# A change to a kernel

A Trainium2 kernel in raw Bass. Each change is traced through the code before it is run; then its result is given, and at the end why.

## The inputs

From the reference program:

~~~python
D_MODEL = 1024
BATCH = 1
SEQ = 512
DEPTH = 1
CHUNK = 64
HEAD_DIM = 64
N_HEADS_A = 8
N_HEADS_B = 8
WIDTH_A = N_HEADS_A * HEAD_DIM
WIDTH_B = N_HEADS_B * HEAD_DIM
Q_BLOCK = 128
LEFT_CHUNKS = 8
BAND_CHUNKS = LEFT_CHUNKS + 1
BAND = BAND_CHUNKS * CHUNK
REL_CLIP = 128
N_REL = 2 * REL_CLIP + 1
D_FF = 2816
EPS = 1e-6
N_MOD = 9
FORGET_BIAS_CENTER = 3.0
NEG_INF = -1e30
IN_SIZES = (WIDTH_A, WIDTH_A, WIDTH_A, N_HEADS_A, WIDTH_B, WIDTH_B, WIDTH_B, D_MODEL, D_MODEL)
IN_COLS = sum(IN_SIZES)
kernel_name = "hybrid_fox_chunkrel_macaron_block"
_drawn_inputs = setup_inputs
def setup_inputs(seed: int = 0) -> dict:
    key = jax.random.key(seed)
    ks = jax.random.split(key, 24)
    nrm = lambda k, shape, s: jax.random.normal(k, shape, jnp.float32) * s
    L, D = DEPTH, D_MODEL
    return {
        "x": nrm(ks[0], (BATCH, SEQ, D), 1.0),
        "c": nrm(ks[1], (BATCH, D), 1.0),
        "ada_w": nrm(ks[2], (L, D, N_MOD * D), 0.5 * D ** -0.5),
        "ada_b": nrm(ks[3], (L, N_MOD * D), 0.02),
        "norm_ffn1": 1.0 + nrm(ks[4], (L, D), 0.05),
        "ffn1_w_gate": nrm(ks[5], (L, D, D_FF), D ** -0.5),
        "ffn1_w_up": nrm(ks[6], (L, D, D_FF), D ** -0.5),
        "ffn1_w_down": nrm(ks[7], (L, D_FF, D), D_FF ** -0.5),
        "norm_mix": 1.0 + nrm(ks[8], (L, D), 0.05),
        "mix_w_in": nrm(ks[9], (L, D, IN_COLS), D ** -0.5),
        "forget_b": FORGET_BIAS_CENTER + nrm(ks[10], (L, N_HEADS_A), 0.1),
        "branch_gate_b": nrm(ks[11], (L, 2 * D), 0.02),
        "rel_bias": nrm(ks[12], (L, N_HEADS_B, N_REL), 0.5),
        "branch_w_a": nrm(ks[13], (L, WIDTH_A, D), WIDTH_A ** -0.5),
        "branch_w_b": nrm(ks[14], (L, WIDTH_B, D), WIDTH_B ** -0.5),
        "mix_w_out": nrm(ks[15], (L, D, D), D ** -0.5),
        "norm_ffn2": 1.0 + nrm(ks[16], (L, D), 0.05),
        "ffn2_w_gate": nrm(ks[17], (L, D, D_FF), D ** -0.5),
        "ffn2_w_up": nrm(ks[18], (L, D, D_FF), D ** -0.5),
        "ffn2_w_down": nrm(ks[19], (L, D_FF, D), D_FF ** -0.5),
        "final_norm": 1.0 + nrm(ks[20], (D,), 0.05),
    }
def setup_inputs(seed=0):
    import zlib
    import numpy as np
    out = dict(_drawn_inputs(seed))
    spreads = {}
    factors = {'ada_b': 4.029,
     'norm_ffn1': 7.643,
     'norm_mix': 8.0,
     'forget_b': 64.0,
     'branch_gate_b': 50.826,
     'rel_bias': 5.314,
     'norm_ffn2': 7.763}
    for name, (base, spread) in spreads.items():
        noise = np.random.default_rng([zlib.crc32(name.encode()), seed]).standard_normal(out[name].shape)
        drawn = base * np.exp(spread * noise) if base else spread * noise
        out[name] = __import__('jax').numpy.asarray(drawn.astype(out[name].dtype))
    for name, factor in factors.items():
        out[name] = (out[name] * factor).astype(out[name].dtype)
    return out
~~~

## The kernel

This version passes the check below. Parts that the changes do not touch are left out, as marked.

~~~python
from contextlib import ExitStack
import concourse.bass as bass
from concourse import mybir
ALU = mybir.AluOpType
ACT = mybir.ActivationFunctionType
F32 = mybir.dt.float32
F32R = mybir.dt.float32r
BF16 = mybir.dt.bfloat16
ds = bass.ds
P = 128
EPS = 1e-6
NEG_INF = -1e30
BIG = 3.0e38
def hybrid_block(nc, x, c, ada_w, ada_b, norm_ffn1, ffn1_w_gate, ffn1_w_up, ffn1_w_down,
# ... lines 15 to 17 left out
    DT = D // P
    TT = SEQ // P
    FF = ffn1_w_gate.shape[2]
    FT = FF // P
# ... lines 22 to 29 left out
    UT = 8
# ... lines 31 to 37 left out
    U_FA = U_DN1 + 3 * DT
    U_MIX = [U_FA + 1, 0]
# ... lines 40 to 64 left out
    ADA0, ADA1, ADA2 = 4, FT // 2 - 1, DT // 2
# ... lines 66 to 71 left out
    N_LAST = ADA2 * AC2 // P
# ... lines 73 to 75 left out
    assert (ADA0 + ADA1) * AC + ADA2 * AC2 == N_MOD * D
    ctx = ExitStack()
    with ctx:
# ... lines 79 to 125 left out
            adac2 = sb("adac2", [P, ADA2, AC2], stack=in_ffn)
# ... lines 127 to 151 left out
            bias = sb("bias", [P, 2, SEQ], stack=in_mix)
# ... lines 153 to 159 left out
        modrows = prm_in[0:ADA1 * AC // P, :]
# ... lines 161 to 179 left out
        mod_d = nc.dram_tensor("mod_d", [1, ADA1 * AC], F32, kind="Internal").ap()
# ... lines 181 to 208 left out
        ada_step = sem("ada_step")
# ... lines 210 to 212 left out
        ada_sum = sem("ada_sum")
# ... lines 214 to 248 left out
        bias_in = sem("bias_in")
# ... lines 250 to 258 left out
        biased = sem("biased")
# ... lines 260 to 293 left out
        HOME = {U_FA - 3: (pair_of(hH, 6), pair_of(hL, 6)), U_FA - 2: (pair_of(hH, 4), pair_of(hL, 4)),
                U_FA + 2: (wH_y[1][:, :], wL_y[1][:, :]), U_FA + 3: (ptH[:, :UT * P], ptL[:, :UT * P]),
# ... lines 296 to 313 left out
        def sp_ffn(sp, w_gate, w_up, w_down, u_gu, u_dn, ada):
# ... lines 315 to 324 left out
            with sp.Fori(0, DT // 2) as i:
                for k in range(6):
                    k0, n = PARTS[k % 3]
                    sp_load(sp, u_dn, 6, i, k, tiles_of(w_down, ds(i * 2 * P + (k // 3) * P, P), n, k0))
                    if ada and k < 2:
                        sp_ada(sp, ADA1, i, k, i * AC2 + (ADA0 + ADA1) * AC, AC2)
# ... lines 331 to 354 left out
        def _(sp):
# ... lines 356 to 379 left out
            sp_load(sp, U_FA, 0, 0, 0, tiles_of(mix_w_in, slice(OFF_F, OFF_F + P)))
# ... lines 381 to 396 left out
        @block.gpsimd
        def _(pool):
            pool.wait_ge(consts_v, 3)
            nc.gpsimd.affine_select(out=ident[:, :], in_=ident[:, :], compare_op=ALU.not_equal, fill=1.0, base=0,
                                    pattern=[[-1, P]], channel_multiplier=1).then_inc(ident_made, 1)
            def first_rows(b):
                pool.wait_ge(adas_in[b][0], 32)
                nc.gpsimd.tensor_scalar(adasp[:, b, :], adas[:, b, 0, :], csilu[:, 0:1], None, ALU.mult).then_inc(adasp_step, 1)
                for k in range(1, ROWS_P):
                    scaled = sqx[:, 0:AC] if k % 2 else sqx[:, AC:]
                    pool.wait_ge(adasp_step, (b * ROWS_P + k) * 2 - 1 - b)
                    nc.gpsimd.tensor_scalar(scaled, adas[:, b, k, :], csilu[:, k:k + 1], None, ALU.mult).then_inc(adasp_step, 1)
                    pool.wait_ge(adasp_step, (b * ROWS_P + k) * 2 - b)
                    nc.gpsimd.tensor_tensor(adasp[:, b, :], scaled, adasp[:, b, :], ALU.add).then_inc(adasp_step, 1)
            def relative_table():
                pool.wait_ge(unit_done, 2)
                pool.dma_start(rel[:, :], rel_bias[0, :, :]).then_inc(rel_in, 16)
                pool.wait_ge(rel_in, 16)
                half = SEQ + P - (N_REL - 1)
                nc.gpsimd.tensor_copy(relx[:, :half], rel[:, N_REL - 1:N_REL].to_broadcast([HB, half])).then_inc(relx_done, 1)
                nc.gpsimd.tensor_copy(relx[:, half:], rel[:, N_REL - 1:0:-1]).then_inc(relx_done, 1)
                pool.wait_ge(relx_done, 2)
                pool.dma_start(relx_d, relx[:, :]).then_inc(relx_out, 16)
                pool.wait_ge(relx_out, 16)
                pool.dma_start(rels_d[:, :, 0:SEQ + 7], bass.AP(relx_d.tensor, P - 7, [[SEQ + P, HB], [-8, 16], [1, SEQ + 7]])
                               ).then_inc(rels_out, 16)
                pool.wait_ge(rels_out, 16)
            def relative_biases(i):
                skewed = bass.AP(rels_d.tensor, 2 * i * 16 * (SEQ + 8) + 7, [[SEQ + 8, 32], [-1, 8], [1, SEQ]])
                pool.dma_start(relb_d[2 * i:2 * i + 2, :, :].rearrange("h (a b) s -> (h a) b s", b=8), skewed).then_inc(relb_out, 16)
            def biases_b(i):
                pool.wait_ge(biased, 8 * i + START)
                pool.dma_start(bias[:, :, :], relb_d.rearrange("h p s -> p h s")[:, 2 * i:2 * i + 2, :]).then_inc(bias_in, 16)
                pool.wait_ge(bias_in, 16 * (i + 1))
                late = bias[:, :, SEQ - P // 2:]
                nc.gpsimd.affine_select(out=late, in_=late, compare_op=ALU.is_ge, fill=NEG_INF, base=-P // 2,
                                        pattern=[[0, 2], [0, P // 2]], channel_multiplier=1).then_inc(bias_masked, 1)
            def biases_a(i):
                if i:
                    pool.wait_ge(biased, 8 * (PAIRS + i) + START)
                for t in T_ORDER:
                    w = P * (t + 1)
                    pool.dma_start(biasA[:, :, T_OFF[t]:T_OFF[t] + w],
                                   negF_d[2 * i:2 * i + 2, 0:w].partition_broadcast(P)).then_inc(biasA_in, 16)
                pool.wait_ge(biasA_in, 16 * TT * (i + 1))
                for t in T_ORDER:
                    own = biasA[:, :, T_OFF[t] + P * t:T_OFF[t] + P * (t + 1)]
                    nc.gpsimd.affine_select(out=own, in_=own, compare_op=ALU.is_ge, fill=NEG_INF, base=0,
                                            pattern=[[0, 2], [-1, P]], channel_multiplier=1).then_inc(biasA_masked, 1)
            pool.wait_ge(ssq_x, TT)
            for n in range(N_NORMS):
                ts = HALF_T[(n - 1) % 2] if n else slice(0, TT)
                pool.wait_ge(ms_done, n + 1)
                nc.gpsimd.tensor_tensor(nrm[:, 1, ts], nrm[:, 0, ts], mhalf[:, ts], ALU.pow).then_inc(pow_done, 1)
                if n == 0:
                    for b in range(ADA0):
                        first_rows(b)
                    pool.wait_ge(pow_done, 1)
                    def row_out(i):
                        pool.wait_ge(mod_done, i + 1 + START)
                        pool.dma_start(mod_d[:, ds(i * AC, AC)], modrow).then_inc(modrow_out, 16)
                    row_out(0)
                    relative_table()
                    for i in range(PAIRS):
                        relative_biases(i)
                        row_out(i + 1)
                    with pool.Fori(PAIRS + 1, ADA1) as i:
                        row_out(i)
                    pool.wait_ge(modrow_out, 16 * ADA1)
                    pool.dma_start(modrows, mod_d.rearrange("a (r n) -> (a r) n", n=P)).then_inc(modrows_in, 16)
                if n == 2:
# ... lines 468 to 473 stand in the diff
                    pool.dma_start(negF_d, fgate[:, 5, :]).then_inc(negF_out, 16)
                    pool.wait_ge(negF_out, 16)
                    pool.wait_ge(unit_done, U_FA + 3)
                    biases_a(0)
                    biases_b(2)
                    biases_b(3)
                    for i in range(1, PAIRS):
                        biases_a(i)
        @block.scalar
        def _(act):
            def wait_apart(s, v):
                act.wait_ge(s, v)
            def prep(base, stride, i, k, n=UT):
                u = base + k
                if u >= U_END:
                    return
                s = u % 2
                act.wait_ge(raw_in[s], landed(base, stride, i, k))
                if u >= 2:
                    act.wait_ge(unit_done, u - 1 + i * stride)
                nc.scalar.activation(wH[s][:, :n * P], raw[s][:, :n * P], ACT.Copy).then_inc(hi_done, 1)
            def first_prep(u, units):
                r, h, _, landed_in = first_slot(u if u < N_FIRST else u - N_FIRST)
                act.wait_ge(landed_in, 16 if u < N_FIRST else 32)
                if units:
                    act.wait_ge(unit_done, units)
                nc.scalar.activation(h[:, :], r[:, :], ACT.Copy).then_inc(hi_done, 1)
            def prep_home(u, units):
                act.wait_ge(raw_in[u % 2], landed(u, 0, 0, 0))
                act.wait_ge(unit_done, units)
                nc.scalar.activation(home(u)[0], raw[u % 2][:, :], ACT.Copy).then_inc(hi_done, 1)
            def normed():
                for d in range(DT):
                    if d == 2:
                        for u in (2, 3):
                            first_prep(u, 0)
                    act.wait_ge(tmp_done, d + 1)
                    nc.scalar.activation(hH[:, d, :], tmp[:, d % 2, :], ACT.Identity,
                                         bias=mod[:, M_SH[0] + d:M_SH[0] + d + 1]).then_inc(hH_done, 1)
            def half_high(n, e, tiles):
                for d in tiles:
                    act.wait_ge(tmp_done, (2 * n - 1 + e) * DT + d + 1)
                    nc.scalar.activation(hH[:, d, HALF[e]], tmp[:, d % 2, HALF[e]], ACT.Identity,
                                         bias=mod[:, M_SH[n] + d:M_SH[n] + d + 1]).then_inc(hH_done, 1)
            def half_square(m, d, e, nth):
                act.wait_ge(xh_done[m], nth)
                nc.scalar.activation(tmp[:, d % 2, HALF[e]], xT[:, d, HALF[e]], ACT.Square).then_inc(sqh_done[m], 1)
            def gate_up(n, u0, ada):
                def silu(i, k):
                    act.wait_ge(prod_done[n][k // 2], i + START)
                    act.wait_ge(unit_done, i * 4 + u0 + k + 1)
                    nc.scalar.activation(sg[:, k // 2, :], bank[:, k, :], ACT.Silu).then_inc(silu_done[n][k // 2], 1)
                def hi(i, j):
                    wait_apart(prod_done[n][j], i + 1 + START)
                    nc.scalar.activation(actH[:, ds(i * 2 + j, 1), :], pr[:, j:j + 1, :], ACT.Copy).then_inc(actH_done[n], 1)
                for j in range(2):
                    if ada:
                        first_prep(N_FIRST + j, j + 1)
                    else:
                        prep_home(u0 + N_FIRST + j, u0 + (1, N_FIRST)[j])
                    silu(0, 2 * j)
                for j in range(2):
                    hi(0, j)
                with act.Fori(1, FT // 2) as i:
                    for k in range(4):
                        if ada and k == 3:
                            act.wait_ge(ada_step, i * DT)
                            nc.scalar.activation(adacH[:, :], adac[:, :], ACT.Copy).then_inc(ada_hi, 1)
                        prep(u0, 4, i, k + 2)
                        if k % 2 == 0:
                            silu(i, k)
                        else:
                            hi(i, k // 2)
            def squares(m, j, i):
                act.wait_ge(ssqa_done[m], i * 2 + j + START)
                wait_apart(x_done[m][j], i + 1 + START)
                nc.scalar.activation(tmp[:, j:j + 1, :], xT[:, ds(i * 2 + j, 1), :], ACT.Square).then_inc(sq_done[m], 1)
            def down(n, m, u0):
                def body(i):
                    for k in range(6):
                        prep(u0, 6, i, k + 2, PARTS[(k + 2) % 3][1])
                        if k % 3 == 2:
                            squares(m, k // 3, i)
                            if n == 1:
                                t = ds(i * 2 + k // 3, 1)
                                nc.scalar.activation(xg[:, t, :], xT[:, t, :], ACT.Copy,
                                                     scale=prm[:, ds(i * 2 + (C_NF + k // 3), 1)]).then_inc(xg_done, 1)
                with act.Fori(0, DT // 2 - 1) as i:
                    body(i)
            def last_down(m, u0):
                i, u7 = DT // 2 - 1, u0 + 3 * DT - 3
                prep(u0, 6, i, 2, PARTS[2][1])
                prep_home(u7, u0)
                prep_home(u7 + 1, u0)
                squares(m, 0, i)
                if m == 2:
                    last_scaled(DT - 2, slice(0, SEQ))
                act.wait_ge(raw_in[(u7 + 2) % 2], landed(u7 + 2, 0, 0, 0))
                act.wait_ge(unit_done, u7 - 1)
                nc.scalar.activation(home(u7 + 2)[0][:, :PARTS[2][1] * P], raw[(u7 + 2) % 2][:, :PARTS[2][1] * P],
                                     ACT.Copy).then_inc(hi_done, 1)
                if m == 0:
                    prep_home(U_FA, u7)
                act.wait_ge(ssqa_done[m], DT - 2 + START)
                half_square(m, DT - 1, 0, 1)
            def last_scaled(t, cols):
                nc.scalar.activation(xg[:, t, cols], xT[:, t, cols], ACT.Copy,
                                     scale=prm[:, C_NF + t:C_NF + t + 1]).then_inc(xg_done, 1)
            def to_out():
                for e in range(2):
                    if e:
                        half_square(2, DT - 1, e, e + 1)
                    last_scaled(DT - 1, HALF[e])
                    act.wait_ge(newton, 3 * (N_NORMS - 1 + e))
                    for t in range(e * TT // 2, (e + 1) * TT // 2):
                        act.wait_ge(yt_done[0], t + 1)
                        nc.scalar.activation(y_row(t)[:, :SEQ], bank[:, Y_BANK[0][t], :], ACT.Copy,
                                             scale=nrm[:, 4, t:t + 1]).then_inc(y_ready[0], 1)
                act.wait_ge(y_ready[0], TT)
# ... lines 593 to 607 stand in the diff
                act.wait_ge(yH_ready, DT)
                prep_home(U_OUT + 6, U_OUT)
                prep_home(U_OUT + 7, U_OUT)
                squares(1, 0, i)
                prep_home(U_GU2, U_OUT + 5)
                act.wait_ge(ssqa_done[1], 4 + START)
                half_square(1, 5, 0, 1)
                act.wait_ge(ssqa_done[1], 5 + START)
                half_square(1, 6, 0, 2)
                prep_home(U_GU2 + 1, U_OUT)
                act.wait_ge(ssqh_done, 1)
                half_square(1, 7, 0, 3)
                prep_home(U_GU2 + 2, U_OUT)
                half_square(1, 5, 1, 4)
                half_high(2, 0, range(0, 2))
                half_square(1, 6, 1, 5)
                half_high(2, 0, range(2, 4))
                act.wait_ge(ssqh_done, 3)
                half_square(1, 7, 1, 6)
                prep_home(U_GU2 + 3, U_OUT + 6)
                half_high(2, 0, range(4, DT))
                half_high(2, 1, range(DT))
            def forget_exp():
                act.wait_ge(fa_act, 1)
                nc.scalar.activation(fgate[:, 1, :], fgate[:, 0, :], ACT.Exp, scale=-1.0).then_inc(fa_act, 1)
            def forget_logs():
                act.wait_ge(fa_act, 2)
                nc.scalar.activation(fgate[:, 2, :], fgate[:, 1, :], ACT.Ln, bias=1.0).then_inc(fa_act, 1)
                act.wait_ge(fa_act, 3)
                nc.scalar.activation(fgate[:, 4, :], fgate[:, 2, :], ACT.Exp, scale=-1.0).then_inc(fa_act, 1)
            def pairs(br):
                u0 = U_MIX[br]
                def body(i, first=False):
                    for pp in range(2):
                        g = i * 2 + (4 * br + pp)
                        k0 = 5 * pp
                        made = first and pp == 0
                        for k, dst, sc in ((0, qHH, SCALE), (1, kHL, 1.0)):
                            if not made:
                                prep(u0, 10, i, k0 + k + 2)
                            act.wait_ge(s_done, g * 8 + START)
                            act.wait_ge(unit_done, i * 10 + u0 + k0 + k + 1)
                            for other in range(2 - k):
                                for h in range(2):
                                    nc.scalar.activation(dst[head_rows(h ^ other), h, :], bank[head_rows(h), k, :], ACT.Copy,
                                                         scale=sc).then_inc(qhi, 1)
                        if made:
                            forget_exp()
                            prep(u0, 10, i, k0 + 3)
                        act.wait_ge(unit_done, i * 10 + u0 + k0 + 3)
                        nc.scalar.activation(vT[:, :], bank[:, B_V if made else 0, :], ACT.Copy).then_inc(v_copied, 1)
                        if made:
                            forget_logs()
                        prep(u0, 10, i, k0 + 4)
                        for h in range(2):
                            for n, t in enumerate(T_ORDER):
                                w = P * (t + 1)
                                act.wait_ge(biased, g * 8 + (4 * h + n + 1) + START)
                                nc.scalar.activation(prob[:, h, T_OFF[t]:T_OFF[t] + w], prob[:, h, T_OFF[t]:T_OFF[t] + w],
                                                     ACT.Exp, scale=-1.0, bias=negmax[:, h, t:t + 1],
                                                     accum_out=rowsum[:, h, t:t + 1]).then_inc(exp_done, 1)
                            if h == 0:
                                act.wait_ge(v_turned, g + 1)
                                for e in range(2):
                                    nc.scalar.activation(vHL[:, e, :, head_rows(e)], turned_v(e), ACT.Copy).then_inc(vhi, 1)
                        def gate(n):
                            wait_apart(unit_done, i * 10 + u0 + k0 + 4 + n)
                            col = i * 4 + C_GB + ORDER[br] * DT + 2 * pp + n
                            nc.scalar.activation(gbuf[:, ds(i * 4 + 2 * pp + n, 1), :], bank[:, n:n + 1, :], ACT.Identity,
                                                 bias=prm[:, ds(col, 1)]).then_inc(d_free[n], 1)
                        def turned_hi(h):
# ... lines 679 to 745 left out
            act.wait_ge(unit_done, U_FA + 1)
# ... lines 747 to 762 left out
        def _(dve):
# ... lines 764 to 789 left out
            def ada_row(i):
                dve.wait_ge(ada_sum, i)
# ... lines 792 to 861 left out
            def half_tiles(n, e, d):
                q = 2 * n - 1 + e
                for t in (d, d + 1):
                    scaled(n, q, t, HALF[e], B_BC[e])
                for t in (d, d + 1):
                    low(n, q, t, HALF[e])
            def prep_home(u, n=UT):
                dve.wait_ge(hi_done, u + 1)
                h, l = home(u)
                V.tensor_tensor(l[:, :n * P], raw[u % 2][:, :n * P], f32(h[:, :n * P]), ALU.subtract).then_inc(lo_done, 1)
# ... lines 872 to 914 left out
            def gate_up(n, u0, ada):
# ... lines 916 to 940 left out
                for j in range(2):
                    if ada:
                        first_prep(N_FIRST + j)
                    else:
                        prep_home(u0 + N_FIRST + j)
                    product(0, j)
                for j in range(2):
                    lo(0, j)
                if ada:
                    body(1)
                with dve.Fori(1 + int(ada), FT // 2) as i:
                    body(i)
            def residual(m, j, i, b, u):
                dve.wait_ge(unit_done, u)
                V.scalar_tensor_tensor(out=xT[:, ds(i * 2 + j, 1), :], in0=bank[:, b:b + 1, :],
                                       scalar=gres[:, m, ds(i * 2 + j, 1)], in1=xT[:, ds(i * 2 + j, 1), :],
                                       op0=ALU.mult, op1=ALU.add).then_inc(x_done[m][j], 1)
            def add_squares(m, j, i):
                if isinstance(i, int) and 2 * i + j == DT - 1:
                    return
                dve.wait_ge(sq_done[m], i * 2 + j + 1)
                dve.wait_ge(ssqa_done[m], i * 2 + j + START)
                V.tensor_tensor(ssqa[:, :], ssqa[:, :], tmp[:, j, :], ALU.add).then_inc(ssqa_done[m], 1)
            def down(n, m, u0, ada):
                def columns():
                    c0, c1 = ADA0 * AC // P, (ADA0 + ADA1) * AC // P
                    dve.wait_ge(ada_sum, ADA1 + 1)
                    V.tensor_tensor(mod[:, c0:c1], bank[:, B_ADA, 0:c1 - c0], prm[:, C_AB + c0:C_AB + c1], ALU.add).then_inc(mod_done, 1)
                    dve.wait_ge(mod_done, ADA1 + 1 + START)
                    V.tensor_scalar(gres[:, 0, :], mod[:, M_G[0]:M_G[0] + DT], 0.5, None, ALU.mult).then_inc(cols_done, 1)
                    scale_columns(1, C_NM)
                    V.tensor_copy(gres[:, 1, :], mod[:, M_G[1]:M_G[1] + DT]).then_inc(cols_done, 1)
                    dve.wait_ge(cols_done, 3)
                def body(i):
                    for k in range(6):
                        if ada and isinstance(i, int) and i == 0 and k == 2:
                            columns()
                        if k % 3 == 2:
                            residual(m, k // 3, i, 5 + k // 3, i * 6 + u0 + k + 1)
                        prep(u0, 6, i, k + 2, PARTS[(k + 2) % 3][1])
                        if k % 3 == 2:
                            add_squares(m, k // 3, i)
                        if ada and k in (1, 3):
                            ada_rows(ADA1, i, range(4 * (k // 2), 4 * (k // 2) + 4), AC2, adac2[:, ds(i, 1), :])
                if ada:
                    body(0)
                with dve.Fori(int(ada), DT // 2 - 1) as i:
                    body(i)
            def last_down(m, u0):
                i, u7 = DT // 2 - 1, u0 + 3 * DT - 3
                def ada_half(q):
                    ada_rows(ADA1, i, range(4 * q, 4 * q + 4), AC2, adac2[:, i:i + 1, :])
                prep(u0, 6, i, 2, PARTS[2][1])
                prep_home(u7)
                if m == 0:
                    ada_half(0)
                prep_home(u7 + 1)
                residual(m, 0, i, 5, u7)
                add_squares(m, 0, i)
                prep_home(u7 + 2, PARTS[2][1])
                if m == 0:
                    prep_home(U_FA)
                    ada_half(1)
                half_residual(m, DT - 1, 0, 1, B_DOWN[0])
            def to_out():
                for e in range(2):
                    if e:
                        half_residual(2, DT - 1, e, U_END, B_DOWN[e])
                    mean_squares(N_NORMS - 2 + e, HALF_T[e])
                    rstd(N_NORMS - 2 + e, HALF_T[e])
                    for t in range(e * TT // 2, (e + 1) * TT // 2):
                        dve.wait_ge(yt_done[1], t + 1)
                        V.tensor_scalar(y_row(t)[:, SEQ:], bank[:, Y_BANK[1][t], :], nrm[:, 4, t:t + 1], None,
                                        ALU.mult).then_inc(y_ready[1], 1)
            def to_mix():
                mean_squares(1, HALF_T[0])
                diagonals(1, HALF_T[0])
                prep_home(U_FA + 1)
# ... lines 1019 to 1032 stand in the diff
            def to_ffn():
                i = DT // 2 - 2
                prep_home(U_OUT + 6)
                residual(1, 0, i, 0, U_OUT + 5)
                prep_home(U_OUT + 7)
                add_squares(1, 0, i)
                half_residual(1, 5, 0, 1, B_OUT[0][0])
                half_add(5, 0, 1)
                prep_home(U_GU2)
                half_residual(1, 6, 0, 2, B_OUT[0][1])
                half_add(6, 0, 2)
                half_residual(1, 7, 0, 3, B_OUT[0][2])
                prep_home(U_GU2 + 1)
                mean_squares(3, HALF_T[0])
                prep_home(U_GU2 + 2)
                half_residual(1, 5, 1, U_OUT + 6, B_OUT[1][0])
                diagonals(3, HALF_T[0])
                half_add(5, 1, 4)
                dve.wait_ge(gs_done, 2)
                dve.wait_ge(bc_done, 4)
                half_tiles(2, 0, 0)
                half_residual(1, 6, 1, U_OUT + 7, B_OUT[1][1])
                half_add(6, 1, 5)
                half_tiles(2, 0, 2)
                half_residual(1, 7, 1, U_OUT + 8, B_OUT[1][2])
                prep_home(U_GU2 + 3)
                half_tiles(2, 0, 4)
                mean_squares(4, HALF_T[1])
                half_tiles(2, 0, 6)
                diagonals(4, HALF_T[1])
                dve.wait_ge(bc_done, 5)
                for d in range(0, DT, 2):
                    half_tiles(2, 1, d)
            def forget_sums():
                z = fgate
                dve.wait_ge(fa_act, 2)
                V.tensor_scalar(z[:, 0, :], z[:, 1, :], 1.0, -1.0, ALU.add, ALU.add).then_inc(fa_sem, 1)
                dve.wait_ge(fa_sem, 2)
                V.tensor_tensor(z[:, 5, :], z[:, 1, :], z[:, 0, :], ALU.subtract).then_inc(fa_sem, 1)
                dve.wait_ge(fa_act, 3)
                dve.wait_ge(d_free[0], 3)
                dve.wait_ge(fa_sem, 3)
                V.tensor_tensor(z[:, 0, :], z[:, 2, :], z[:, 3, :], ALU.add).then_inc(fa_sem, 1)
                dve.wait_ge(fa_act, 4)
                V.tensor_tensor(z[:, 5, :], z[:, 5, :], z[:, 4, :], ALU.mult).then_inc(fa_sem, 1)
                dve.wait_ge(fa_sem, 5)
                V.tensor_tensor(z[:, 0, :], z[:, 0, :], z[:, 5, :], ALU.add).then_inc(fa_sem, 1)
                dve.wait_ge(fa_sem, 6)
                V.tensor_tensor_scan(z[:, 5, :], ones[0:HA, 0:1].to_broadcast([HA, SEQ]), z[:, 0, :], 0.0,
                                     ALU.mult, ALU.add).then_inc(negF_done, 1)
            def pairs(br):
                u0 = U_MIX[br]
                def body(i, first=False):
                    for pp in range(2):
                        g = i * 2 + (4 * br + pp)
                        k0 = 5 * pp
                        made = first and pp == 0
                        if made:
                            dve.wait_ge(qL_zeroed, 1)
                        else:
                            prep(u0, 10, i, k0 + 2)
                        for h in range(2):
                            dve.wait_ge(qhi, g * 6 + 4)
                            V.scalar_tensor_tensor(out=qL[head_rows(h), h, :], in0=bank[head_rows(h), 0, :], scalar=SCALE,
                                                   in1=f32(qHH[head_rows(h), h, :]), op0=ALU.mult, op1=ALU.subtract).then_inc(d_free[0], 1)
                        for h in range(2):
                            dve.wait_ge(qhi, g * 6 + 5 + h)
                            V.tensor_tensor(kHL[head_rows(1 - h), h, :], bank[head_rows(h), 1, :], f32(kHL[head_rows(h), h, :]),
                                            ALU.subtract).then_inc(d_free[1], 1)
                        prep(u0, 10, i, k0 + 3)
                        prep(u0, 10, i, k0 + 4)
                        def biased_scores(h):
# ... lines 1105 to 1210 left out
            dve.wait_ge(ada_sum, ADA1 + 2)
            V.tensor_tensor(mod[:, N_MOD * DT - N_LAST:], bank[:, B_LAST, 0:N_LAST],
                            prm[:, C_AB + N_MOD * DT - N_LAST:C_AB + N_MOD * DT], ALU.add).then_inc(mod_done, 1)
            dve.wait_ge(mod_done, ADA1 + 2 + START)
# ... lines 1215 to 1236 left out
        def _(pe):
# ... lines 1238 to 1302 left out
            def part(u, b, tiles, q, e):
                pe.wait_ge(lo_done, u + 1 + FREE)
                wh, wl = home(u)
                for t in tiles:
                    pe.wait_ge(hL_done, q * DT + t + 1)
                    cols = slice(t * P, (t + 1) * P)
                    ins = three(bank[:, b, HALF[e]], (wh[:, cols], wl[:, cols]), (hH[:, t, HALF[e]], hL[:, t, HALF[e]]),
                                t == 0, t == DT - 1)
                return ins
            def half_squares(m, e, q):
                if m != 1:
                    pe.wait_ge(ssqa_done[m], DT - 1 + START)
                else:
                    pe.wait_ge(ssqh_done, 2 * e + 2)
                if e:
                    pe.wait_ge(ms_done, q)
                ts = range(e * TT // 2, (e + 1) * TT // 2)
                for t in ts:
                    T.matmul(bank[:, B_SSQ, t:t + 1], ssqa[:, t * P:(t + 1) * P], ones[:, 0:1], start=t == ts[0], stop=False)
                pe.wait_ge(sqh_done[m], (e + 1) * (1, 3, 1)[m])
                for t in ts:
                    ins = T.matmul(bank[:, B_SSQ, t:t + 1], tmp[:, 1, t * P:(t + 1) * P], ones[:, 0:1], start=False, stop=t == ts[-1])
                ins.then_inc(ssq_ps, 1)
# ... lines 1326 to 1330 left out
            def ada_sums(i):
# ... lines 1332 to 1334 left out
                T.matmul(bank[0:1, B_ADA, :], onesr[:, 0:1], adacL[:, :], start=False, stop=True).then_inc(ada_sum, 1)
            def last_sums(cols):
                pe.wait_ge(ada_step, DT * (ADA1 + ADA2))
                for n in cols:
                    b, e = n // (AC2 // P), n % (AC2 // P)
                    ins = T.matmul(bank[:, B_LAST, n:n + 1], adac2[:, b, e * P:(e + 1) * P], ones[:, 0:1], start=True, stop=True)
                return ins
# ... lines 1342 to 1348 left out
                ins.then_inc(bc_done, 1)
            def gate_up(n, u0, ada):
                def body(i, k0):
                    for k in range(k0, 4):
                        pe.wait_ge((silu_done, prod_done)[k % 2][n][k // 2], i + START)
                        h_unit(i * 4 + u0 + k, (u0 + k) % 2, bank[:, k, :]).then_inc(unit_done, 1)
                    if ada:
                        ada_sums(i)
                if ada:
                    first_units()
                with pe.Fori(1, FT // 2) as i:
                    body(i, 0)
            def down(n, m, u0, ada):
                def body(i):
                    for k in range(6):
                        k0, cnt = PARTS[k % 3]
                        j = k // 3
                        if k % 3 == 0:
                            pe.wait_ge(x_done[m][j], i + START)
                        pe.wait_ge(actL_done[n], k0 + cnt + START)
                        u = i * 6 + u0 + k
                        pe.wait_ge(lo_done, u + 1 + FREE)
                        for q in range(cnt):
                            f = k0 + q
                            ins = three(bank[:, 5 + j, :], tile((u0 + k) % 2, q), (actH[:, f, :], actL[:, f, :]),
                                        f == 0, f == FT - 1)
                        ins.then_inc(unit_done, 1)
                        if ada and isinstance(i, int) and k == 1:
                            pe.wait_ge(modrows_in, 16)
                            pe.wait_ge(mod_done, ADA1 + START)
                            rows = ADA1 * AC // P
                            T.transpose(bank[:, B_ADA, :rows], modrows, ident[:rows, :rows]).then_inc(ada_sum, 1)
                if ada:
                    body(0)
                with pe.Fori(int(ada), DT // 2 - 1) as i:
                    body(i)
            def last_down(m, u0):
                i, u6, u7 = DT // 2 - 1, u0 + 3 * DT - 6, u0 + 3 * DT - 3
                q = (1, 3, N_NORMS - 2)[m]
                pe.wait_ge(x_done[m][0], i + START)
                for k in range(3):
                    k0, cnt = PARTS[k]
                    pe.wait_ge(lo_done, u6 + k + 1 + FREE)
                    for n in range(cnt):
                        ins = three(bank[:, 5, :], tile((u6 + k) % 2, n), (actH[:, k0 + n, :], actL[:, k0 + n, :]),
                                    k0 + n == 0, k0 + n == FT - 1)
                    ins.then_inc(unit_done, 1)
                def some(k, tiles, e, start, stop):
                    wh, wl = home(u7 + k)
                    for n in tiles:
                        f = PARTS[k][0] + n
                        cols = slice(n * P, (n + 1) * P)
                        ins = three(bank[:, B_DOWN[e], HALF[e]], (wh[:, cols], wl[:, cols]), (actH[:, f, HALF[e]], actL[:, f, HALF[e]]),
                                    start and n == tiles[0], stop and n == tiles[-1])
                    return ins
                pe.wait_ge(x_done[m][1], i + START)
                for k in range(3):
                    pe.wait_ge(lo_done, u7 + k + 1 + FREE)
                    ins = some(k, range(PARTS[k][1]), 0, k == 0, k == 2)
                ins.then_inc(half_done[m], 1)
                pe.wait_ge(x_done[m][0], i + 1 + START)
                some(2, range(0, 3), 1, True, False)
                half_squares(m, 0, q)
                some(2, range(3, 6), 1, False, False).then_inc(unit_done, 1)
                if m == 2:
                    for t in range(TT // 2):
                        turned_out(0, t, range(4))
                    for t in range(TT // 2):
                        turned_out(1, t, range(4))
                some(1, range(UT), 1, False, False).then_inc(unit_done, 1)
                if m == 0:
                    half_spread(1, 0)
# ... lines 1421 to 1440 stand in the diff
                for ub in (f, q, k):
                    part(*ub, range(4, DT), 2, 1).then_inc(unit_done, 1)
                pe.wait_ge(lo_done, U_FA + 4 + FREE)
                wh, wl = home(U_FA + 3)
                for t in range(DT):
                    cols = slice(t * P, (t + 1) * P)
                    ins = three(bank[:, B_V, :], (wh[:, cols], wl[:, cols]), (hH[:, t, :], hL[:, t, :]), t == 0, t == DT - 1)
                ins.then_inc(unit_done, 1)
            def to_ffn():
                u4 = U_OUT + 4
                pe.wait_ge(x_done[1][0], 2 + START)
                h_unit(u4, u4 % 2, bank[:, 0, :]).then_inc(unit_done, 1)
                def some(n, tiles, e):
                    wh, wl = home(u4 + 1 + n)
                    for t in tiles:
                        cols = slice(t * P, (t + 1) * P)
                        ins = three(bank[:, B_OUT[e][n], HALF[e]], (wh[:, cols], wl[:, cols]), (hH[:, t, HALF[e]], hL[:, t, HALF[e]]),
                                    t == 0, t == DT - 1)
                    return ins
                pe.wait_ge(x_done[1][1], 2 + START)
                for n in range(3):
                    pe.wait_ge(lo_done, u4 + n + 2 + FREE)
                    some(n, range(DT), 0).then_inc(half_done[1], 1)
                some(0, range(0, 4), 1)
                half_squares(1, 0, 3)
                some(0, range(4, DT), 1).then_inc(unit_done, 1)
                some(1, range(0, 4), 1)
                half_spread(3, 0)
                some(1, range(4, DT), 1).then_inc(unit_done, 1)
                pe.wait_ge(xh_done[1], 4)
                some(2, range(DT), 1).then_inc(unit_done, 1)
                def units(us, tiles, e):
                    for u in us:
                        ins = part(U_GU2 + u, u, tiles, 3 + e, e)
                        if e and tiles[-1] == DT - 1:
                            ins.then_inc(unit_done, 1)
                units((0, 1, 2), (0, 1), 0)
                units((0, 1, 2), (2, 3), 0)
                half_squares(1, 1, 4)
                units((0, 1, 2), (4, 5), 0)
                units((3,), range(0, 6), 0)
                half_spread(4, 1)
                units(range(N_FIRST), (6, 7), 0)
                for t in (0, 2):
                    units(range(N_FIRST), (t, t + 1), 1)
                for u in range(N_FIRST):
                    units((u,), range(4, DT), 1)
            def turned_out(e, t, qs):
                for q in qs:
                    pe.wait_ge(xg_done, 4 * e + q + 1 + (e == 1 and q == 3 and t >= TT // 2))
                    ins = T.transpose(bank[:, Y_BANK[e][t], q * P:(q + 1) * P], xg[:, 4 * e + q, t * P:(t + 1) * P], ident[:, :])
                if q == 3:
                    ins.then_inc(yt_done[e], 1)
            def pairs(br):
                u0 = U_MIX[br]
                def body(i, first=False):
                    for pp in range(2):
                        g = i * 2 + (4 * br + pp)
                        k0 = 5 * pp
                        def unit(k, b, ks=range(DT)):
                            return h_unit(i * 10 + u0 + k0 + k, (u0 + k0 + k) % 2, bank[:, b, :], ks)
                        def flat(hh):
                            return bank[:, S_BANK[hh]:S_BANK[hh] + 3, :].rearrange("p a b -> p (a b)")
                        def scores():
                            for hh in range(2):
                                pe.wait_ge(o_ready[hh], g + START)
                            for t in T_ORDER:
                                w = P * (t + 1)
                                cols = slice(t * P, (t + 1) * P)
                                if made and t == T_ORDER[-1]:
                                    pe.wait_ge(v_copied, 1)
                                for hh in range(2):
# ... lines 1513 to 1629 left out
            half_squares(2, 1, N_NORMS - 1)
# ... lines 1631 to 1656 left out
~~~

## The check

Each version is built for the chip and then run in the instruction-level simulator with its race detector on. The run must end, and the outputs must be finite and agree with the reference within bounds. A version can fail by a data race, a semaphore race, a deadlock, NaN or inf, wrong values, a read of memory that it has not written, or a refusal by the build. The simulator fills memory that was never written with NaN and refuses most reads of bytes that still belong to an earlier tile.

## Change 1, to the kernel above

~~~diff
--- before.py
+++ after.py
@@ -468,6 +468,7 @@
                     pool.wait_ge(unit_done, U_FA)
                     nc.gpsimd.memset(f32(qL[:, :, :]), 0.0).then_inc(qL_zeroed, 1)
                     pool.wait_ge(relb_out, 16 * PAIRS)
+                    pool.wait_ge(ada_sum, ADA1 + 2)
                     biases_b(0)
                     biases_b(1)
                     pool.wait_ge(negF_done, 1)
@@ -593,15 +594,13 @@
                 act.dma_start(out[0, (TT - 1) * P:, :SEQ], y_row(TT - 1)[:, :SEQ]).then_inc(out_sent, 16)
             def to_mix():
                 prep_home(U_FA + 1, U_FA - 2)
-                half_high(1, 0, range(0, 2))
+                half_high(1, 0, range(0, 4))
                 act.wait_ge(ada_step, DT * (ADA1 + ADA2))
                 prep_home(U_FA + 2, 0)
-                half_high(1, 0, range(2, 4))
                 half_square(0, DT - 1, 1, 2)
                 act.wait_ge(unit_done, U_FA)
-                half_high(1, 0, range(4, 6))
+                half_high(1, 0, range(4, DT))
                 prep_home(U_FA + 3, U_FA)
-                half_high(1, 0, range(6, DT))
                 half_high(1, 1, range(DT))
             def to_ffn():
                 i = DT // 2 - 2
@@ -1019,14 +1018,14 @@
                 dve.wait_ge(gs_done, 1)
                 dve.wait_ge(bc_done, 2)
                 half_tiles(1, 0, 0)
+                half_tiles(1, 0, 2)
                 prep_home(U_FA + 2)
-                half_tiles(1, 0, 2)
                 half_residual(0, DT - 1, 1, U_FA, B_DOWN[1])
                 half_tiles(1, 0, 4)
-                prep_home(U_FA + 3)
                 mean_squares(2, HALF_T[1])
                 half_tiles(1, 0, 6)
                 diagonals(2, HALF_T[1])
+                prep_home(U_FA + 3)
                 dve.wait_ge(bc_done, 3)
                 for d in range(0, DT, 2):
                     half_tiles(1, 1, d)
@@ -1421,20 +1420,17 @@
                 some(0, range(UT), 1, False, True).then_inc(unit_done, 1)
             def to_mix():
                 f, q, k = (U_FA, B_FA), (U_FA + 1, 0), (U_FA + 2, 1)
-                part(*f, (0, 1), 1, 0)
-                last_sums(range(0, 4))
-                part(*q, (0, 1), 1, 0)
-                last_sums(range(4, 12))
-                part(*f, (2, 3), 1, 0)
-                part(*q, (2, 3), 1, 0)
-                half_squares(0, 1, 2)
+                for t in range(0, DT, 2):
+                    part(*f, (t, t + 1), 1, 0)
+                    last_sums(range(2 * t, 2 * t + 2))
+                    part(*q, (t, t + 1), 1, 0)
+                    if t == 2:
+                        half_squares(0, 1, 2)
+                    ins = last_sums(range(2 * t + 2, 2 * t + 4))
+                ins.then_inc(ada_sum, 1)
                 part(*k, range(0, 4), 1, 0)
-                last_sums(range(12, N_LAST)).then_inc(ada_sum, 1)
-                for ub in (f, q, k):
-                    part(*ub, (4, 5), 1, 0)
                 half_spread(2, 1)
-                for ub in (f, q, k):
-                    part(*ub, (6, 7), 1, 0)
+                part(*k, range(4, DT), 1, 0)
                 for t in (0, 2):
                     for ub in (f, q, k):
                         part(*ub, (t, t + 1), 2, 1)
~~~

### Trace

1. The diff, hunk by hunk.
 - Pool, n == 2: adds `pool.wait_ge(ada_sum, ADA1 + 2)` before `biases_b(0)`, and so before the DMA into `bias`.
 - ACT `to_mix`: `half_high(1, 0, ...)` is regrouped as tiles 0..3, then `ada_step`, `prep_home(U_FA + 2, 0)`, `half_square`, `unit_done` U_FA, tiles 4..7, `prep_home(U_FA + 3, U_FA)`. It touches hH, tmp and the homes.
 - DVE `to_mix`: `half_tiles(1, 0, 2)` moves ahead of `prep_home(U_FA + 2)`, and `prep_home(U_FA + 3)` moves after `diagonals(2, ...)`.
 - PE `to_mix`: f, q and `last_sums` interleave in a loop, `half_squares(0, 1, 2)` comes at t == 2, the `ada_sum` increment follows t == 6, and k runs around `half_spread(2, 1)`. Banks: B_FA, 0, 1, B_LAST, B_SSQ, and the spread bank.

2. Column coverage. DT = 8, FT = 22, ADA1 = 10, ADA2 = 4. With AC = 512, as the 512-wide `bank[0:1, B_ADA, :]` row suggests, the assert gives 14*512 + 4*AC2 = 9216, so AC2 = 512 and N_LAST = 16. The loop sums: t=0 gives 0..1 and 2..3; t=2 gives 4..5 and 6..7; t=4 gives 8..9 and 10..11; t=6 gives 12..13 and 14..15. All 16 columns are made once, and `ins` at the end is the matmul of column 15. The count closes.

3. Accumulation bits. Does `start=True` in `last_sums` clear the bits of an open f or q group? The Trainium skill's PSUM page says a first matmul clears a whole 2 KiB bank over the quadrants written. The old order issued `last_sums(range(12, N_LAST))` while f, q and k were all open, and continued each at tiles 4..7 without start. B_LAST must therefore differ from B_FA, 0 and 1, or the checked version would have lost partial sums. `half_squares` opens and closes its own group, and the old order also put it between the parts of f and q. `half_spread(2, 1)` was likewise issued with all three open. Each half-1 part with t == 0 starts only after half 0 of its bank is finished: k's tiles 4..7 now precede that loop. No group loses bits.

4. PSUM readers beside the moved matmuls. `half_residual` reads B_DOWN[1] after U_FA, and `half_tiles` reads B_BC[0]; both were already unordered against early `last_sums` columns in the old order. `mean_squares(2)` reads B_SSQ after `half_squares`; the old code issued columns 12..15 after that too, unordered against the read. B_LAST is thus separate from these banks. DVE reads B_LAST only after `ada_sum` reaches 12, which PE gives on column 15. PE matmuls complete in program order by the skill's TensorE page, so that increment covers all sixteen.

5. Is there a cycle across ACT, DVE and PE?
 - PE f(0,1), q(0,1), f(2,3), q(2,3) need `hL_done` 9..12, plus `lo_done` for U_FA and U_FA+1. DVE reaches both before `prep_home(U_FA + 2)`.
 - DVE `half_tiles(1,0,2)` needs ACT's high parts of tiles 2,3; ACT now issues tiles 0..3 before any wait on `ada_step`.
 - DVE `prep_home(U_FA + 2)` waits `hi_done` from ACT's `prep_home(U_FA + 2, 0)`, which follows tiles 0..3 and `ada_step`; the last `ada_half(1)` is earlier on DVE in `last_down`.
 - DVE `half_residual` waits U_FA, already given by `some(0, ..., 1, ...)`. ACT `half_square(0, 7, 1, 2)` follows it, giving `sqh_done[0]` = 2.
 - PE `half_squares` then finishes, so `mean_squares(2)` passes. DVE tiles 4,5 precede that and tiles 6,7 follow; ACT takes 4..7 after `unit_done` U_FA.
 - ACT `prep_home(U_FA + 3, U_FA)` follows tile 7, whose tmp DVE makes before its own `prep_home(U_FA + 3)`.
 - Pool's pow for n = 2 is issued before the new wait, so `diagonals(2)` and `half_spread(2, 1)` are not held by it.
 Every edge points backward, so no cycle appears.

6. Counters. `hi_done` and `lo_done` keep the order U_FA+1, +2, +3 on their engines; `hH_done`, `tmp_done` and `hL_done` keep tile order. `ada_sum` is raised by PE alone: 10 rows, the transpose, the last sums, so 12 = ADA1 + 2 is its final value, the one DVE already waits for. Pool's wait cannot be met by another increment.

7. hH and hL as homes. U_FA-3 sits in tiles 6,7 and U_FA-2 in tiles 4,5. PE reads them in `some(0)` and `some(1)`, which end by U_FA. ACT still waits `unit_done` U_FA before tiles 4..7; DVE's low parts come after `half_residual`, which waits the same. Tiles 2,3 moved ahead of the `ada_step` wait, but `tmp_done` for them follows `bc_done` 2, which PE raises after `some(1)`. That closes the hH overlap.

8. tmp. `half_square` writes tmp slot 1, HALF[1], whereas the half-0 tiles use HALF[0]. The half-1 tiles begin after `bc_done` 3, which PE raises after `half_squares` has read slot 1. No overlap.

9. adac2 against `bias`. They belong to `in_ffn` and `in_mix`, stacks that plausibly share bytes. Previously the `ms_done` chain put Pool's biases after columns 0..11 only; now `half_squares` follows columns 0..5, so that chain protects less. The new wait, on the increment of column 15, orders the `bias` DMAs after every read of adac2.

10. qL. The memset of qL stands before the new wait, after `unit_done` U_FA and `ms_done` 3. Could qL lie on adac2's blocks 1 or 2, which columns 6..11 read? The old chain covered those columns and the new one does not. qL's allocation is left out, so an overlap cannot be shown. ACT's `prep_home(U_FA + 3, U_FA)` into ptH was never ordered after columns 12..15. It was ordered after 0..11 only loosely, since tiles 4,5 need nothing from PE beyond U_FA; ptH therefore does not lie on adac2.

11. Weighing. The riskiest new access is the `bias` load beside later reads of adac2, and `pool.wait_ge(ada_sum, ADA1 + 2)` closes it. The qL memset remains a possible but unshown overlap. Arithmetic, bits, counters and waits hold, so the forecast is a pass, with a data race as the remaining risk.

Verdict before the run: it passes the check (chance of passing: 77 in 100).

### Result

The version passed the check. It also gave the right result on a Trainium2 chip.

## Why change 1 passed

A near version failed with a data race:

~~~text
RaceCondition: Single-core race (core 0)
WRITE(bias) without proper synchronization with prior op READ(adac2) which is PE instruction #1881, but this WRITE is only synchronized with PE instructions through #1880. The current op is SDMA packets on SWDGE queue 0 (qPoolDynamic) engines 0,1,2,3,4,5,6,7,8,9,10,11,12,13,14,15 (#18 on engine 0).
Prior Instruction I-5074 :  PE Matmult wait:S[ada_step]>=112 out=[dt.float32@bank_set+1542:[[4096, 128], [1, 1]]] in=[dt.float32@ones_set:[[128, 128], [1, 1]], dt.float32@adac2_set+768:[[2048, 128], [1, 128]]] start_tensor_calc=True stop_tensor_calc=True tile_size=(128, 128) tile_position=(0, 0) 
[cut]
~~~

From that version to this one:

~~~diff
--- before.py
+++ after.py
@@ -469,4 +469,5 @@
                     nc.gpsimd.memset(f32(qL[:, :, :]), 0.0).then_inc(qL_zeroed, 1)
                     pool.wait_ge(relb_out, 16 * PAIRS)
+                    pool.wait_ge(ada_sum, ADA1 + 2)
                     biases_b(0)
                     biases_b(1)
~~~

The tight spot is the `bias` load. `adac2` is allocated with `stack=in_ffn` and `bias` with `stack=in_mix`; the message shows that the two share bytes.

Before the change, Pool reached `biases_b(0)` through `ms_done`, which DVE raises after PE's `half_squares(0, 1, 2)`. Columns 0..11 came earlier on PE and so were covered. The change puts that call at `t == 2`, after columns 0..5 only.

The near version shows the gap. Its matmul reads `adac2_set+768` with row step 2048 = 4 * 512, so 768 = 512 + 2 * 128: block 1, piece 2, column 6. The output agrees: 1542 = 3 * 512 + 6. Column 6 is the first one after `half_squares`, which fits "only synchronized with PE instructions through #1880" against #1881.

The line that differs, `pool.wait_ge(ada_sum, ADA1 + 2)`, asks for 10 + 2 = 12. PE reaches it with the increment on column 15. The Trainium skill's TensorE page says matmuls complete in program order, so that wait puts the DMA after every `adac2` read. The rule comes from the message and the code: a DMA that overwrites shared bytes must be ordered after their last reader.

The new wait closes no cycle. Pool's pow for n == 2 is issued before it, and nothing printed that PE needs before column 15 comes later from Pool.

The trace in hindsight. The forecast was right. Step 9 decided it: after the move the old chain covers columns 0..5, and the new wait covers all sixteen. The near run confirms this at column 6, and confirms step 2's AC2 = 512.

One statement is false, in step 10: "It was ordered after 0..11 only loosely". The printed waits on that ACT path (`raw_in`, `unit_done` U_FA, and tiles 4,5 behind `half_residual`) order it after none of the columns. What the SP load of that unit waits for is left out.

The layout of qL and ptH is not printed, so step 10 left qL open and could only infer ptH's place from the earlier pass. The pass settles for the simulator that the early qL memset raises no race, though it stands before the new wait.

To carry over. When a matmul group whose completion indirectly releases a buffer is moved ahead of other reads of that buffer, list the reads now issued after it and find a wait that covers the last one before the bytes are reused.
